# A change to a kernel

A Trainium2 kernel in Tile for eight cores. Each change is traced through the code before it is run; then its result is given, and at the end why.

## The inputs

From the reference program:

~~~python
D_MODEL = 1024
BATCH = 1
SEQ = 256
DEPTH = 1
POOL_WIDTH = D_MODEL // 2
POOL_WINDOWS = (2, 4, 8, 16)
N_POOL_GROUPS = len(POOL_WINDOWS)
POOL_GROUP = POOL_WIDTH // N_POOL_GROUPS
N_HEADS = 8
HEAD_DIM = 64
ATTN_WIDTH = N_HEADS * HEAD_DIM
MOBA_BLOCK = 256
MOBA_TOPK = 3
Q_CHUNK = 32
D_FF = 4 * D_MODEL
N_BRANCHES = 2
IN_WIDTH = POOL_WIDTH + 3 * ATTN_WIDTH + N_BRANCHES * D_MODEL
EPS = 1e-6
NEG = -1e30
kernel_name = "hybrid_pool_moba_gated_block"
_drawn_inputs = setup_float32
def setup_float32(seed: int = 0) -> dict:
    key = jax.random.key(0)
    ks = jax.random.split(key, 16)
    f32 = jnp.float32
    def nrm(k, shape, fan_in):
        return jax.random.normal(k, shape, f32) * (fan_in ** -0.5)
    def gain(k, shape):
        return 1.0 + 0.02 * jax.random.normal(k, shape, f32)
    L = DEPTH
    return {
        "x": jax.random.normal(ks[0], (BATCH, SEQ, D_MODEL), f32),
        "norm_mix_pre": gain(ks[1], (L, D_MODEL)),
        "w_in": nrm(ks[2], (L, D_MODEL, IN_WIDTH), D_MODEL),
        "b_gate": 0.01 * jax.random.normal(ks[3], (L, N_BRANCHES * D_MODEL), f32),
        "pool_w": nrm(ks[4], (L, N_POOL_GROUPS, POOL_GROUP, POOL_GROUP), POOL_GROUP),
        "pool_scale": gain(ks[5], (L, POOL_WIDTH)),
        "w_branch_pool": nrm(ks[6], (L, POOL_WIDTH, D_MODEL), POOL_WIDTH),
        "w_branch_attn": nrm(ks[7], (L, ATTN_WIDTH, D_MODEL), ATTN_WIDTH),
        "w_out": nrm(ks[8], (L, D_MODEL, D_MODEL), D_MODEL),
        "norm_mix_post": gain(ks[9], (L, D_MODEL)),
        "norm_mlp_pre": gain(ks[10], (L, D_MODEL)),
        "w_up": nrm(ks[11], (L, D_MODEL, D_FF), D_MODEL),
        "w_down": nrm(ks[12], (L, D_FF, D_MODEL), D_FF),
        "norm_mlp_post": gain(ks[13], (L, D_MODEL)),
    }
def setup_float32(seed=0):
    import zlib
    import numpy as np
    out = dict(_drawn_inputs(seed))
    spreads = {}
    factors = {'norm_mix_pre': 3.095,
     'b_gate': 23.742,
     'pool_scale': 10.784,
     'norm_mix_post': 10.387,
     'norm_mlp_pre': 44.023,
     'norm_mlp_post': 54.194}
    for name, (base, spread) in spreads.items():
        noise = np.random.default_rng([zlib.crc32(name.encode()), seed]).standard_normal(out[name].shape)
        drawn = base * np.exp(spread * noise) if base else spread * noise
        out[name] = __import__('jax').numpy.asarray(drawn.astype(out[name].dtype))
    for name, factor in factors.items():
        out[name] = (out[name] * factor).astype(out[name].dtype)
    return out
def setup_inputs():
    return {k: jnp.asarray(v).astype(jnp.bfloat16) for k, v in setup_float32(0).items()}
~~~

## The kernel

This version passes the check below.

~~~python
import numpy as np
import ml_dtypes
import concourse.bass as bass
from concourse import mybir
BF = mybir.dt.bfloat16
F32 = mybir.dt.float32
OP = mybir.AluOpType
AF = mybir.ActivationFunctionType
AX = mybir.AxisListType
ET = mybir.EngineType
GROUPS = [list(range(8))]
EPS = 1e-6
def input_shard_spec():
    allc = ("core_a", "core_b", "hbm")
    return {
        "w_in": (None, None, allc),
        "w_up": (None, None, allc),
        "w_down": (None, allc, None),
    }
def _tables():
    bf = ml_dtypes.bfloat16
    t = np.arange(256)
    p = np.arange(128)
    band = np.zeros((8, 128, 272), dtype=np.float32)
    aug = np.zeros((8, 2, 2, 256), dtype=np.float32)
    cf = np.zeros((8, 128, 18), dtype=np.float32)
    for c in range(8):
        w = 2 ** (c // 2 + 1)
        cnt = np.minimum(t + 1, w).astype(np.float32)
        s = t[:, None]
        full = ((s <= t[None, :]) & (s > t[None, :] - w)).astype(np.float32)
        full -= np.diag(cnt)
        full /= w
        band[c, :, 0:144] = full[0:128, 0:144]
        band[c, :, 144:272] = full[128:256, 128:256]
        slope = 2.0 ** -(c + 1)
        aug[c, 0, 0] = slope
        aug[c, 0, 1] = t
        aug[c, 1, 0] = -slope * t
        aug[c, 1, 1] = 1.0
        cf[c, :, 0:16] = (w / cnt)[None, 0:16]
        cf[c, :, 16] = 0.125 if c == 1 else 1.0
    tab = np.concatenate([band.astype(bf), cf.view(bf)], axis=2)
    return tab, aug.astype(bf)
def kernel(tc, ins, outs):
    nc = tc.nc
    tab_np, aug_np = _tables()
    tab_d = nc.inline_tensor(tab_np, name="ctab_band")
    aug_d = nc.inline_tensor(aug_np, name="ctab_aug")
    def after(dma, other):
        tc.add_manual_dep(
            dma.ins, other.ins.name,
            mybir.DependencyInfo(mybir.DependencyClass.Sync, mybir.DependencyReason.DATA), reason="load order")
    with tc.sbuf_pool(name="sb", bufs=1) as P, tc.psum_pool(name="ps", bufs=1) as PS, tc.manual_schedule(
        engines={ET.PE, ET.Activation, ET.DVE, ET.SP}
    ):
        cnt = [0]
        def bank(tag, shape, dt=F32):
            cnt[0] += 1
            return PS.tile(shape, dt, tag=tag, bufs=1, name=f"{tag}_{cnt[0]}")
        def sb(name, shape, dt=F32):
            return P.tile(shape, dt, name=name)
        x = ins["x"][0]
        xt = [sb(f"xt{h}", [128, 1024], BF) for h in range(2)]
        vec = sb("vec", [8, 128], BF)
        vec2 = sb("vec2", [4, 128], BF)
        vec3 = sb("vec3", [8, 128], BF)
        gmix = sb("gmix", [128, 256], BF)
        gmlp = sb("gmlp", [128, 256], BF)
        nc.scalar.dma_start(out=vec[:], in_=ins["norm_mix_pre"][0].rearrange("(k p) -> k p", p=128))
        for h in range(2):
            nc.sync.dma_start(out=xt[h][:], in_=x[128 * h : 128 * h + 128, :])
        win_v = ins["w_in"][0].rearrange("(k p) n -> p k n", p=128)
        win = {}
        for k0, kn in ((0, 2), (2, 2), (4, 2), (6, 2)):
            wt = sb(f"win{k0}", [128, kn, 512], BF)
            nc.sync.dma_start(out=wt[:], in_=win_v[:, k0 : k0 + kn, :])
            for i in range(kn):
                win[k0 + i] = wt[:, i, :]
        ident = sb("ident", [128, 128], BF)
        mask = sb("mask", [128, 128], BF)
        nc.gpsimd.memset(ident[:], 0.0)
        nc.gpsimd.affine_select(out=ident[:], in_=ident[:], compare_op=OP.not_equal, fill=1.0, base=0,
                                pattern=[[-1, 128]], channel_multiplier=1)
        nc.gpsimd.memset(mask[:], 0.0)
        nc.gpsimd.affine_select(out=mask[:], in_=mask[:], compare_op=OP.is_ge, fill=-1e30, base=0,
                                pattern=[[-1, 128]], channel_multiplier=1)
        fw = sb("fw", [128, 256], BF)
        nc.vector.memset(fw[:], 0.0)
        epst = sb("epst", [128, 1])
        nc.vector.memset(epst[:], EPS)
        onesf = sb("onesf", [128, 128])
        nc.vector.memset(onesf[:], 1.0)
        dmy = sb("dmy", [128, 1])
        fbox = [bank("fill", [128, 512])]
        def fill(n, cols=256):
            fbank = fbox[0]
            for _ in range(n):
                nc.tensor.matmul(fbank[:, 0:cols], fw[:, 0:128], fw[:, 0:cols], start=True, stop=True, skip_group_check=True)
        def trans(out, in_, n):
            nc.tensor.transpose(out, in_, ident[0:n, 0:n])
        nc.scalar.activation(dmy[:], epst[:], AF.Sqrt)
        nc.scalar.dma_start(out=vec2[:], in_=ins["pool_scale"][0].rearrange("(k p) -> k p", p=128))
        fill(8)
        a32 = sb("a32", [32, 4, 32], BF)
        nc.vector.tensor_copy(a32[:], ident[0:32, 0:32].unsqueeze(1).to_broadcast([32, 4, 32]))
        a32v = a32[:].rearrange("p j t -> p (j t)")
        m32p = bank("w2", [128, 128])
        nc.tensor.matmul(m32p[:], a32v, a32v, start=True, stop=True)
        m32 = sb("m32", [128, 128])
        nc.vector.tensor_copy(m32[:], m32p[:])
        fill(2)
        xg = sb("xg", [128, 8, 256], BF)
        xsq = sb("xsq", [128, 1024], BF)
        sx = sb("sx", [128, 2])
        g1ps = bank("mm0", [128, 8], BF)
        g1T = sb("g1T", [128, 8])
        trans(g1ps[:], vec[:], 8)
        nc.vector.tensor_copy(g1T[:], g1ps[:])
        srt = sb("srt", [128, 2])
        late = []
        for h in range(2):
            ts = slice(128 * h, 128 * h + 128)
            tl = [
                (0, 2, bank(("mm1", "mm2")[h], [128, 2, 128], BF)),
                (2, 3, bank(f"w{h}", [128, 3, 128], BF)),
                (5, 3, bank(("w2", "fill")[h], [128, 3, 128], BF)),
            ]
            nc.scalar.activation(xsq[:], xt[h][:], AF.Square, accum_out=sx[:, h : h + 1])
            for k0, kn, tp in tl:
                for k in range(kn):
                    trans(tp[:, k, :], xt[h][:, 128 * (k0 + k) : 128 * (k0 + k) + 128], 128)
                if k0 < 5:
                    nc.vector.tensor_tensor(
                        out=xg[:, k0 : k0 + kn, ts], in0=tp[:],
                        in1=g1T[:, k0 : k0 + kn].unsqueeze(2).to_broadcast([128, kn, 128]), op=OP.mult)
                else:
                    late.append((ts, tp))
        nc.scalar.activation(srt[:], sx[:], AF.Sqrt, scale=1.0 / 1024, bias=epst[:])
        for ts, tp in late:
            for k in range(3):
                nc.scalar.activation(xg[:, 5 + k, ts], tp[:, k, :], AF.Copy, scale=g1T[:, 5 + k : 6 + k])
        nc.vector.reciprocal(srt[:], srt[:])
        poolw = sb("poolw", [128, 4, 128], BF)
        nc.sync.dma_start(out=poolw[:], in_=ins["pool_w"][0].rearrange("g c d -> c g d"))
        pid = nc.sync.partition_id()
        pidr = bass.ds(pid, 1)
        tab = sb("tab", [128, 308], BF)
        nc.sync.dma_start(out=tab[:], in_=tab_d[pidr, :, :].rearrange("o p f -> (o p) f"))
        band = tab[:, 0:272]
        cf = tab[:, 272:308].bitcast(F32)
        wbp = sb("wbp", [128, 4, 2, 64], BF)
        for r in range(2):
            nc.sync.dma_start(
                out=wbp[:, :, r, :],
                in_=ins["w_branch_pool"][0][:, bass.ds(pid * 64 + 512 * r, 64)].rearrange("(g p) d -> p g d", p=128))
        aug = sb("aug", [2, 2, 256], BF)
        nc.sync.dma_start(out=aug[:], in_=aug_d[pidr, :, :, :].rearrange("o p a f -> (o p) a f"))
        wo = sb("wo", [128, 8, 1024], BF)
        wo_v = ins["w_out"][0].rearrange("(r c d) n -> r d c n", r=2, c=8)
        def load_wo(c0, c1, ev=None):
            for r in range(2):
                d = nc.sync.dma_start(out=wo[64 * r : 64 * r + 64, c0:c1, :], in_=wo_v[r, :, c0:c1, :])
                if ev is not None:
                    after(d, ev)
        load_wo(0, 2)
        bgr = sb("bgr", [4, 64], BF)
        nc.sync.dma_start(out=bgr[:], in_=ins["b_gate"][0].rearrange("(w c) -> w c", w=4)[:, bass.ds(pid * 64, 64)])
        xres = sb("xres", [128, 256], BF)
        def jt(t):
            return t[:]
        nc.sync.dma_start(out=jt(xres), in_=x[bass.ds(pid * 32, 32), :].rearrange("t (j f) -> j t f", j=4))
        def brows(t, name):
            nc.sync.dma_start(out=jt(t), in_=ins[name][0].rearrange("(j f) -> j f", j=4).unsqueeze(1).to_broadcast([4, 32, 256]))
        nc.sync.dma_start(out=vec3[:], in_=ins["norm_mlp_pre"][0].rearrange("(k p) -> k p", p=128))
        brows(gmix, "norm_mix_post")
        zps = [bank(f"mm{b}", [128, 256]) for b in range(4)]
        zT = sb("zT", [128, 4, 256], BF)
        def zmm(b, k):
            lhsT = win[k].rearrange("p (q b) -> p b q", b=4)[:, b, :]
            nc.tensor.matmul(zps[b][:], lhsT, xg[:, k, :], start=(k == 0), stop=(k == 7))
        rps = bank("w2", [128, 256])
        rstd = sb("rstd", [128, 256])
        for k in range(5):
            for b in range(4):
                zmm(b, k)
            if k == 1:
                for h in range(2):
                    dgn = sb(f"dgn{h}", [128, 128])
                    nc.vector.tensor_scalar(dgn[:], ident[:], srt[:, h : h + 1], None, OP.mult)
                    nc.tensor.matmul(rps[:, 128 * h : 128 * h + 128], onesf[:], dgn[:], start=True, stop=True)
                nc.scalar.activation(rstd[:], rps[:], AF.Copy, scale=cf[:, 16:17])
                nc.scalar.activation(dmy[:], epst[:], AF.Exp)
        zr = sb("zr", [64, 8, 256], BF)
        pbuf = sb("pbuf", [64, 8, 256], BF)
        obuf = [sb(f"obuf{i}", [64, 8, 128], BF) for i in range(2)]
        mr = [sb(f"mr{w}", [128, 8, 32], BF) for w in range(2)]
        hb = [sb(f"hb{h}", [128, 8, 128], BF) for h in range(2)]
        rv = [sb(f"rv{h}", [128, 8, 4, 32], BF) for h in range(2)]
        fb = sb("fb", [128, 8, 256], BF)
        with tc.collective(
            replica_groups=GROUPS,
            shared_outs=[a[:] for a in (zr, pbuf, *obuf, *mr, *hb, *rv, fb)],
            sems=11,
        ) as cc:
            sem = cc.sems
            bc = cc.remote_dma_broadcast_einops
            n = 0
            for b in range(4):
                zmm(b, 5)
                zmm(b, 6)
                zmm(b, 7)
                ze = nc.vector.tensor_tensor(out=zT[:, b, :], in0=zps[b][:], in1=rstd[:], op=OP.mult)
                n += bc(zr[b::4], zT[:, b, :], remote_sem=sem[0], rearrange="R (S a) t -> S a R t")
            cc.wait_inc(sem[0], n, acquire=[zr[:]])
            wba = sb("wba", [64, 8, 2, 64], BF)
            for r in range(2):
                d = nc.sync.dma_start(
                    out=wba[:, :, r, :],
                    in_=ins["w_branch_attn"][0][:, bass.ds(pid * 64 + 512 * r, 64)].rearrange("(e p) d -> p e d", p=64))
                after(d, ze)
            load_wo(2, 5, ze)
            v2ps = bank("w2", [128, 16], BF)
            trans(v2ps[:, 0:4], vec2[0:4, :], 4)
            psT = sb("psT", [128, 4])
            nc.vector.tensor_scalar(psT[:], v2ps[:, 0:4], 0.5, None, OP.mult)
            pwp = bank("fill", [128, 4, 128], BF)
            for g in range(4):
                trans(pwp[:, g, :], poolw[:, g, :], 128)
            pwT = sb("pwT", [128, 4, 128], BF)
            for g in range(4):
                nc.scalar.activation(pwT[:, g, :], pwp[:, g, :], AF.Copy, scale=psT[:, g : g + 1])
            w2b = sb("w2b", [64, 8, 128], BF)
            S = [bank(f"w{i}", [128, 256]) for i in range(2)]
            for i in range(2):
                w = 128 * (i + 1)
                qs = slice(128 * i, 128 * i + 128)
                nc.tensor.matmul(S[i][:, 0:w], aug[:, 0, qs], aug[:, 1, 0:w], start=True, stop=False, skip_group_check=True)
                nc.tensor.matmul(S[i][:, qs], ident[:], mask[:], start=False, stop=False, skip_group_check=True)
            for q in range(2):
                w2p = bank(f"mm{q}", [64, 4, 128])
                for e in range(4):
                    ee = 4 * q + e
                    nc.tensor.matmul(
                        w2p[:, e, :], pwT[:, ee // 2, 64 * (ee % 2) : 64 * (ee % 2) + 64],
                        wbp[:, ee // 2, :, :].rearrange("p r d -> p (r d)"), start=True, stop=True)
                nc.scalar.copy(w2b[:, 4 * q : 4 * q + 4, :], w2p[:])
            bgp = bank("w2", [64, 4], BF)
            trans(bgp[:], bgr[:], 4)
            bgT = sb("bgT", [64, 4])
            nc.vector.tensor_scalar(bgT[:], bgp[:], 0.5, None, OP.mult)
            fbox[0] = bank("fill", [128, 512])
            fill(4)
            for i in range(2):
                w = 128 * (i + 1)
                qs = slice(128 * i, 128 * i + 128)
                nc.tensor.matmul(S[i][:, 0:w], zr[:, 1, qs], zr[:, 2, 0:w], start=False, stop=True, skip_group_check=True)
            vt = bank("mm3", [128, 4, 64], BF)
            for h in range(2):
                trans(vt[:, h, :], zr[:, 3, 128 * h : 128 * h + 128], 64)
            for h in range(2):
                trans(vt[:, 2 + h, :], zr[:, 0, 128 * h : 128 * h + 128], 64)
            fill(3)
            vp = sb("vp", [128, 4, 64], BF)
            nm = [sb(f"nm{i}", [128, 1]) for i in range(2)]
            rs = [sb(f"rs{i}", [128, 1]) for i in range(2)]
            ex = [sb(f"ex{i}", [128, 256], BF) for i in range(2)]
            pr = [sb(f"pr{i}", [128, 256], BF) for i in range(2)]
            for i in range(2):
                w = 128 * (i + 1)
                nc.vector.tensor_reduce(nm[i][:], S[i][:, 0:w], AX.X, OP.max, negate=True)
                nc.scalar.activation(ex[i][:, 0:w], S[i][:, 0:w], AF.Exp, bias=nm[i][:], accum_out=rs[i][:])
            nc.vector.tensor_copy(vp[:], vt[:])
            pps = bank("mm0", [64, 256])
            nc.tensor.matmul(pps[:, 128:256], vp[:, 3, :], band[:, 144:272], start=True, stop=False, skip_group_check=True)
            nc.tensor.matmul(pps[:, 128:144], vp[:, 2, :], band[:, 128:144], start=False, stop=True, skip_group_check=True)
            nc.tensor.matmul(pps[:, 0:128], vp[:, 2, :], band[:, 0:128], start=True, stop=True, skip_group_check=True)
            fill(2)
            plT = sb("plT", [64, 256], BF)
            nc.scalar.copy(plT[:, 16:256], pps[:, 16:256])
            for i in range(2):
                w = 128 * (i + 1)
                nc.vector.reciprocal(rs[i][:], rs[i][:])
                nc.vector.tensor_scalar(pr[i][:, 0:w], ex[i][:, 0:w], rs[i][:], 0.5, OP.mult, OP.mult)
                if i == 0:
                    nc.vector.tensor_tensor(out=plT[:, 0:16], in0=pps[:, 0:16], in1=cf[0:64, 0:16], op=OP.mult)
            n = bc(pbuf[:], plT[:], remote_sem=sem[1], repeat="R p t -> S p R t")
            cc.wait_inc(sem[1], n, acquire=[pbuf[:]])
            pt0 = bank("w2", [128, 128], BF)
            trans(pt0[:], pr[0][:, 0:128], 128)
            fill(2)
            pT0 = sb("pT0", [128, 128], BF)
            nc.scalar.copy(pT0[:], pt0[:])
            pt1 = bank("mm3", [128, 256], BF)
            for h in range(2):
                trans(pt1[:, 128 * h : 128 * h + 128], pr[1][:, 128 * h : 128 * h + 128], 128)
            ops = [bank(("mm1", "w0")[i], [64, 128]) for i in range(2)]
            oT = [sb(f"oT{i}", [64, 128], BF) for i in range(2)]
            nc.tensor.matmul(ops[0][:], vp[:, 0, :], pT0[:], start=True, stop=True)
            oe0 = nc.scalar.copy(oT[0][:], ops[0][:])
            pT1 = sb("pT1", [128, 256], BF)
            nc.vector.tensor_copy(pT1[:], pt1[:])
            nc.tensor.matmul(ops[1][:], vp[:, 0, :], pT1[:, 0:128], start=True, stop=False)
            nc.tensor.matmul(ops[1][:], vp[:, 1, :], pT1[:, 128:256], start=False, stop=True)
            oe = nc.vector.tensor_copy(oT[1][:], ops[1][:])
            for i in range(2):
                n = bc(obuf[i][:], oT[i][:], remote_sem=sem[2 + i], repeat="R p t -> S p R t")
                cc.wait_inc(sem[2 + i], n, acquire=[obuf[i][:]])
            load_wo(5, 8, oe0)
            th = sb("th", [128, 2, 256])
            for w in range(2):
                for r in range(2):
                    e = 2 * w + r
                    nc.scalar.activation(th[64 * r : 64 * r + 64, w, :], zr[:, 4 + e, :], AF.Tanh, scale=0.5, bias=bgT[:, e : e + 1])
            nc.scalar.activation(dmy[:], epst[:], AF.Sqrt)
            mT = [sb(f"mT{w}", [128, 256], BF) for w in range(2)]
            def send_m(w):
                n = bc(mr[w][:], mT[w][:].rearrange("p (s t) -> p s t", s=8), remote_sem=sem[4 + w], rearrange="R p S t -> S p R t")
                cc.wait_inc(sem[4 + w], n, acquire=[mr[w][:]])
            yp = bank("mm0", [128, 256])
            fill(5)
            for e in range(8):
                nc.tensor.matmul(yp[:], w2b[:, e, :], pbuf[:, e, :], start=(e == 0), stop=(e == 7))
            nc.vector.scalar_tensor_tensor(mT[0][:], th[:, 0, :], 1.0, yp[:], OP.add, OP.mult)
            send_m(0)
            ya = [bank(("mm2", "w1")[i], [128, 128]) for i in range(2)]
            for i in range(2):
                ts = slice(128 * i, 128 * i + 128)
                for e in range(8):
                    nc.tensor.matmul(ya[i][:], wba[:, e, :, :].rearrange("p r d -> p (r d)"), obuf[i][:, e, :], start=(e == 0), stop=(e == 7))
                me = nc.vector.scalar_tensor_tensor(mT[1][:, ts], th[:, 1, ts], 1.0, ya[i][:], OP.add, OP.mult)
            send_m(1)
            wup_v = ins["w_up"][0].rearrange("(j h p) n -> p h j n", p=128, h=2)
            wup = [sb(f"wup{h}", [128, 4, 512], BF) for h in range(2)]
            for h in range(2):
                for q in range(2):
                    d = nc.sync.dma_start(out=wup[h][:, 2 * q : 2 * q + 2, :], in_=wup_v[:, h, 2 * q : 2 * q + 2, :])
                    after(d, me)
            g2p = bank("w2", [128, 8], BF)
            trans(g2p[:], vec3[:], 8)
            g2T = sb("g2T", [128, 8])
            nc.vector.tensor_copy(g2T[:], g2p[:])
            fill(4)
            mo = bank("w0", [128, 256])
            for w in range(2):
                for c in range(8):
                    for j in range(4):
                        nc.tensor.matmul(
                            mo[32 * j : 32 * j + 32, :], mr[w][:, c, :], wo[:, c, 256 * j : 256 * j + 256],
                            start=(w == 0 and c == 0), stop=(w == 1 and c == 7), tile_position=(0, 32 * j), skip_group_check=True)
            junk = sb("junk", [128, 256])
            s1 = sb("s1", [128, 1])
            nc.scalar.activation(junk[:], mo[:], AF.Square, accum_out=s1[:])
            fill(1)
            n1 = bank("w1", [128, 1])
            nc.tensor.matmul(n1[:], m32[:], s1[:], start=True, stop=True)
            fill(5)
            mg = sb("mg", [128, 256])
            nc.vector.tensor_tensor(out=mg[:], in0=mo[:], in1=gmix[:], op=OP.mult)
            r1 = sb("r1", [128, 1])
            nc.scalar.activation(r1[:], n1[:], AF.Sqrt, scale=1.0 / 1024, bias=epst[:])
            nc.vector.reciprocal(r1[:], r1[:])
            h1b = sb("h1b", [128, 256], BF)
            hT = sb("hT", [128, 2, 128], BF)
            for h in range(2):
                fs = slice(128 * h, 128 * h + 128)
                nc.vector.scalar_tensor_tensor(h1b[:, fs], mg[:, fs], r1[:], xres[:, fs], OP.mult, OP.add)
            for h in range(2):
                fs = slice(128 * h, 128 * h + 128)
                htp = bank(("w2", "mm1")[h], [128, 128], BF)
                trans(htp[:], h1b[:, fs], 128)
                he = nc.vector.tensor_tensor(
                    out=hT[:, h, :].rearrange("p (j t) -> p j t", j=4),
                    in0=htp[:].rearrange("p (j t) -> p j t", j=4),
                    in1=g2T[:].rearrange("p (j h) -> p h j", h=2)[:, h, :].unsqueeze(2).to_broadcast([128, 4, 32]), op=OP.mult)
                n = bc(hb[h][:], hT[:, h, :], remote_sem=sem[6 + h], repeat="R p f -> S p R f")
                cc.wait_inc(sem[6 + h], n, acquire=[hb[h][:]])
            wdn = [sb(f"wdn{i}", [128, 2, 1024], BF) for i in range(2)]
            wdn_v = ins["w_down"][0].rearrange("(m p) n -> p m n", p=128)
            for i in range(2):
                for q in range(2):
                    d = nc.sync.dma_start(out=wdn[i][:, q, :], in_=wdn_v[:, 2 * i + q, :])
                    after(d, he)
            brows(gmlp, "norm_mlp_post")
            fill(5)
            h1 = sb("h1", [128, 256])
            nc.vector.scalar_tensor_tensor(h1[:], mg[:], r1[:], xres[:], OP.mult, OP.add)
            s2 = sb("s2", [128, 1])
            nc.scalar.activation(junk[:], h1[:], AF.Square, accum_out=s2[:])
            n2 = bank("w1", [128, 1])
            nc.tensor.matmul(n2[:], m32[:], s2[:], start=True, stop=True)
            c2 = sb("c2", [128, 1])
            nc.vector.tensor_scalar(c2[:], n2[:], 1.0 / 1024, EPS, OP.mult, OP.add)
            nc.vector.reciprocal(c2[:], c2[:])
            fill(4)
            aps = [bank(f"mm{m}", [128, 256]) for m in range(4)]
            aT = sb("aT", [128, 4, 256], BF)
            def upmm(m, h, j):
                rhs = hb[h][:].rearrange("p r (j t) -> p j r t", j=4)[:, j, :, :]
                nc.tensor.matmul(
                    aps[m][:].rearrange("p (r t) -> p r t", r=8), wup[h][:, j, 128 * m : 128 * m + 128], rhs,
                    start=(h == 0 and j == 0), stop=(h == 1 and j == 3))
            for j in range(4):
                for m in range(4):
                    upmm(m, 0, j)
            ru = [sb(f"ru{m}", [128, 256]) for m in range(4)]
            for m in range(4):
                for j in range(4):
                    upmm(m, 1, j)
                nc.scalar.activation(ru[m][:], aps[m][:], AF.Relu)
                nc.vector.tensor_tensor(out=aT[:, m, :], in0=aps[m][:], in1=ru[m][:], op=OP.mult)
            for h in range(2):
                dps = [bank(((("w0", "w1", "w2", "fill"), ("mm0", "mm1", "mm2", "mm3"))[h])[j], [128, 256]) for j in range(4)]
                def downmm(j, m):
                    c0 = 256 * j + 128 * h
                    nc.tensor.matmul(
                        dps[j][:], wdn[m // 2][:, m % 2, c0 : c0 + 128], aT[:, m, :], start=(m == 0), stop=(m == 3))
                if h == 0:
                    for m in range(4):
                        for j in range(4):
                            downmm(j, m)
                else:
                    for j in range(4):
                        for m in range(4):
                            downmm(j, m)
                dT = sb(f"dT{h}", [128, 4, 256], BF)
                n = 0
                for j in range(4):
                    if j % 2 == 0:
                        nc.scalar.copy(dT[:, j, :], dps[j][:])
                    else:
                        nc.vector.tensor_copy(dT[:, j, :], dps[j][:])
                    n += bc(rv[h][:, :, j, :], dT[:, j, :].rearrange("p (s t) -> p s t", s=8),
                            remote_sem=sem[8 + h], rearrange="R p S t -> S p R t")
                cc.wait_inc(sem[8 + h], n, acquire=[rv[h][:]])
            s3 = sb("s3", [128, 2])
            dg = sb("dg", [128, 256])
            fin = [bank(f"w{h}", [128, 128]) for h in range(2)]
            n3 = bank("w2", [128, 1])
            for h in range(2):
                fs = slice(128 * h, 128 * h + 128)
                for r in range(8):
                    nc.tensor.matmul(fin[h][:], rv[h][:, r, :, :].rearrange("p j t -> p (j t)"), ident[:], start=(r == 0), stop=(r == 7))
                nc.scalar.activation(junk[:, fs], fin[h][:], AF.Square, scale=c2[:], accum_out=s3[:, h : h + 1])
                nc.vector.scalar_tensor_tensor(dg[:, fs], fin[h][:], c2[:], gmlp[:, fs], OP.mult, OP.mult)
            for h in range(2):
                nc.tensor.matmul(n3[:], m32[:], s3[:, h : h + 1], start=(h == 0), stop=(h == 1))
            r3 = sb("r3", [128, 1])
            nc.scalar.activation(r3[:], n3[:], AF.Sqrt, scale=1.0 / 1024, bias=epst[:])
            nc.vector.reciprocal(r3[:], r3[:])
            fo = sb("fo", [128, 256], BF)
            nc.vector.scalar_tensor_tensor(fo[:], dg[:], r3[:], h1[:], OP.mult, OP.add)
            n = bc(fb[:], fo[:], remote_sem=sem[10], repeat="R p f -> S p R f")
            cc.wait_inc(sem[10], n, acquire=[fb[:]])
        out_v = outs[0][0].rearrange("(r t) (j f) -> j t r f", t=32, f=256)
        for j in range(4):
            eng = nc.sync if j % 2 == 0 else nc.scalar
            eng.dma_start(out=out_v[j], in_=fb[32 * j : 32 * j + 32, :, :])
~~~

## The check

Each version is built for the chip and then run in the instruction-level simulator with its race detector on. The run must end, and the outputs must be finite and agree with the reference within bounds. A version can fail by a data race, a semaphore race, a deadlock, NaN or inf, wrong values, a read of memory that it has not written, or a refusal by the build. The simulator fills memory that was never written with NaN and refuses most reads of bytes that still belong to an earlier tile. Tile gives a tile its slot at its first write; tiles of one tag take their slots in the order in which the code first writes them, while other ready work may be reordered; a deadlock over slots is found when the kernel is built.

## Change 1, to the kernel above

~~~diff
--- before.py
+++ after.py
@@ -1,6 +1,7 @@
 import numpy as np
 import ml_dtypes
 import concourse.bass as bass
+from concourse.libnrt import PhysicalAddress, get_dma_mask_from_physical, logical_to_physical_core_id
 from concourse import mybir
 BF = mybir.dt.bfloat16
 F32 = mybir.dt.float32
@@ -450,8 +451,15 @@
             nc.vector.reciprocal(r3[:], r3[:])
             fo = sb("fo", [128, 256], BF)
             nc.vector.scalar_tensor_tensor(fo[:], dg[:], r3[:], h1[:], OP.mult, OP.add)
-            n = bc(fb[:], fo[:], remote_sem=sem[10], repeat="R p f -> S p R f")
-            cc.wait_inc(sem[10], n, acquire=[fb[:]])
+            for arm in tc.SwitchCoreId([ET.Pool], n=512):
+                rank = arm.logical % 8
+                first = arm.logical - rank
+                phys = [logical_to_physical_core_id(first + r, arm.node_id_4, trn_type="TRN2") for r in range(8)]
+                masks = [get_dma_mask_from_physical(p, phys[0]) for p in phys]
+                to = PhysicalAddress.from_phys(phys[0])
+                cc.remote_dma(fb[:, rank, :], fo[:], remote_sem=sem[10], pid=to.pnc, routing_id=arm.pa.rid, dma_engine_mask=masks[rank])
+                if rank == 0:
+                    cc.wait_inc(sem[10], sum(bin(m).count("1") for m in masks), acquire=[fb[:]])
         out_v = outs[0][0].rearrange("(r t) (j f) -> j t r f", t=32, f=256)
         for j in range(4):
             eng = nc.sync if j % 2 == 0 else nc.scalar
~~~

### Trace

1. Hunk one imports `PhysicalAddress`, `get_dma_mask_from_physical` and `logical_to_physical_core_id`; it touches no memory. Hunk two replaces `n = bc(fb[:], fo[:], remote_sem=sem[10], repeat="R p f -> S p R f")` and its unconditional `cc.wait_inc(sem[10], n, acquire=[fb[:]])`. The new code is a switch over core ids on Pool. Each arm sends `fo` (128 x 256 bf16) to `fb[:, rank, :]` at one destination, with `sem[10]`, a route and an engine mask; the wait stands under `if rank == 0:`. No PSUM bank, tag or tile shape changes. The final loop over `out_v[j]` is untouched.

2. Arms by hand. Logical 0 gives rank 0 and first 0; `phys` lists cores 0 to 7 and `to` is `phys[0]`. Logical 3 gives rank 3, first 0, the same `to`, and slice `fb[:, 3, :]`. Logical 7 writes `fb[:, 7, :]`. Logical 511 gives rank 7 and first 504, an arm that a run of eight cores would not take. The eight senders therefore cover `fb[:, 0:8, :]` of rank 0, each slice once. Shapes agree: `fb` is `[128, 8, 256]`, so the slice is 128 x 256 like `fo`. Both are BF, so no cast arises.

3. Can two senders collide at rank 0? The slices are 512 bytes per partition at offsets 512 x rank, so they are disjoint. `fb` is named nowhere else except in `shared_outs` and in the output DMAs. No collision there.

4. Does rank 0 wait for the right count? The masks are `get_dma_mask_from_physical(p, phys[0])` for all eight senders, and the wait is for the sum of their set bits. Each sender passes `masks[rank]`, drawn from the same list. If each engine in the mask posts one increment, the sum is exactly what arrives. The Trainium skill, on DMA, says that participating engines finish independently and only the full count means that all data landed. Whether `remote_dma` counts one per mask bit is decided in an unseen line; the printed arithmetic is consistent.

5. Is `sem[10]` shared? `sems=11` gives indices 0 to 10; the down-projection sends use `sem[8 + h]`, that is 8 and 9. Only the final exchange uses 10, so nothing else can meet its wait.

6. Is the source ready? `fo` is written by DVE from `dg`, `r3` and `h1`, and the send names `fo[:]`, which gives the dependency on that writer. Pool only triggers the DMA and reads no PSUM. `fo` has a tag of its own and is not overwritten afterwards, so it stays valid.

7. What do ranks 1 to 7 receive? Before, `repeat="R p f -> S p R f"` put every sender's slice on every receiver. Now the destination is `to.pnc`, rank 0, in every arm of the group. On rank 3 its own slice is also sent away to rank 0; no local copy into `fb` exists. After the switch rank 3 holds no written byte of `fb`, and its arm has no wait either.

8. Do ranks 1 to 7 still read `fb`? The loop `eng.dma_start(out=out_v[j], in_=fb[32 * j : 32 * j + 32, :, :])` lies outside the switch and has no rank condition. On rank 3, trip j=0 reads partitions 0 to 31 and all eight slices, 4096 bytes per partition; j=3 reads partitions 96 to 127. All four trips read bytes never written on that core and store them in `outs[0]`. Before the change the broadcast plus wait supplied those bytes.

9. Does `fb` hold an earlier tile's bytes on those cores? It is `sb("fb", ...)` in a pool with `bufs=1` and its own name, used once. Nothing earlier lies in that slot, so the bytes carry the fill of never-written memory, which is NaN. Plain DMAs copy it into the output.

10. Could only rank 0's output be compared? No printed line says so. The kernel writes the complete output on every core, and the old exchange delivered all eight slices to each one. A check that takes core 0 alone would hide the fault; that remains the main doubt.

11. Could a deadlock come first? Rank 0 waits for sends that each core makes without waiting for rank 0's result, and the other ranks wait for nothing in this exchange. No cycle appears. Whether the builder accepts the switch on Pool beside `manual_schedule` is not shown.

12. Weighing: the missing delivery on seven cores holds on every schedule. Rank 0 should come out right, while ranks 1 to 7 should store NaN from `fb` into their outputs. The class of never-written reads is the near neighbour; since the simulator fills such memory with NaN, the failure is expected to show as NaN in the output.

Verdict before the run: it produces NaN or inf (chance of passing: 23 in 100).

### Result

The version read memory that it had not written, or went out of bounds.

~~~text
concourse.bass_interp.WorkerFailure: Worker process crashed during simulation: 3 (exit code 1), 5 (exit code 1)
Worker 3 raised RuntimeError: Attempt to read data for sbuf tensor fb_265 (id: 51) accessed memory that's uninitialized
(The other workers' errors are in this exception's `raised`, and on stderr.)
~~~

## Why change 1 failed

Another version passed the same check. Against the failing version:

~~~diff
--- before.py
+++ after.py
@@ -86,6 +86,8 @@
         nc.gpsimd.memset(mask[:], 0.0)
         nc.gpsimd.affine_select(out=mask[:], in_=mask[:], compare_op=OP.is_ge, fill=-1e30, base=0,
                                 pattern=[[-1, 128]], channel_multiplier=1)
+        fb = sb("fb", [128, 8, 256], BF)
+        nc.gpsimd.memset(fb[:], 0.0)
         fw = sb("fw", [128, 256], BF)
         nc.vector.memset(fw[:], 0.0)
         epst = sb("epst", [128, 1])
@@ -198,7 +200,6 @@
         mr = [sb(f"mr{w}", [128, 8, 32], BF) for w in range(2)]
         hb = [sb(f"hb{h}", [128, 8, 128], BF) for h in range(2)]
         rv = [sb(f"rv{h}", [128, 8, 4, 32], BF) for h in range(2)]
-        fb = sb("fb", [128, 8, 256], BF)
         with tc.collective(
             replica_groups=GROUPS,
             shared_outs=[a[:] for a in (zr, pbuf, *obuf, *mr, *hb, *rv, fb)],
~~~

The message names `fb_265` on worker 3 and lists 5 as failing too. Each arm sets `to = PhysicalAddress.from_phys(phys[0])`, so all eight sends `cc.remote_dma(fb[:, rank, :], fo[:], ...)` land in rank 0's `fb`. The removed `repeat="R p f -> S p R f"` broadcast had filled every core's `fb`. The output loop was left unconditional: `eng.dma_start(out=out_v[j], in_=fb[32 * j : 32 * j + 32, :, :])`. On core 2 nothing writes `fb`, so the read is refused. The `if rank == 0:` wait is not the cause: a wait only orders later accesses to `fb`, and none of the bytes would arrive on core 2 anyway. The deciding rule, refusal of unwritten bytes, comes from the message; the missing writer comes from the code.

The repair moves `fb = sb("fb", [128, 8, 256], BF)` up and adds `nc.gpsimd.memset(fb[:], 0.0)`. That silences the read on cores 1 to 7 without delivering data: by the code they now store zeros. The pass suggests that only rank 0's output is compared, which no printed line states.

On a chip (not run) cores 1 to 7 would copy leftover SBUF bytes to their own outputs without complaint, while rank 0 receives all eight slices. Whether that harms anything depends on who reads those outputs, which is not shown.

The trace in hindsight. The forecast of failure and its place were right, but not the form: NaN in the output was expected, and the read itself was refused. Steps 7 and 8 decided it. Step 9 is false in "Plain DMAs copy it into the output": the simulator stopped at the read, so "store them in `outs[0]`" in step 8 did not happen either. Step 12 is false in "the failure is expected to show as NaN in the output": it showed as "accessed memory that's uninitialized". Step 3 is false in "named nowhere else except in `shared_outs` and in the output DMAs": `fb` also stands in its `sb` call and in `acquire=[fb[:]]`, without effect on the finding. Step 10 is false in "would hide the fault": the refusal precedes any comparison. Step 4 rested on an unseen increment count, and step 11 left the builder's acceptance open; the build succeeded. Step 11 is also inexact in "the other ranks wait for nothing in this exchange": after the switch their output DMAs wait for the largest total that any arm announced, but the join pads their own count up to it, so no cycle follows.

To carry over. When an all-core broadcast becomes a send to one rank, check every later read of the destination buffer on the other ranks: if it stays unconditional there and nothing else on those ranks writes the buffer, they read bytes that nothing wrote.
